# A change to a kernel

A Trainium2 kernel in Tile. Each change is traced through the code before it is run; then its result is given, and at the end why.

## The inputs

From the reference program:

~~~python
D_MODEL = 2048
BATCH = 1
SEQ = 256
DEPTH = 1
HEAD_DIM = 64
N_MIXERS = 4
HEADS_PER_MIXER = 8
GROUP_WIDTH = HEADS_PER_MIXER * HEAD_DIM
MIX_WIDTH = N_MIXERS * GROUP_WIDTH
N_HEADS_TOTAL = N_MIXERS * HEADS_PER_MIXER
SCALE = HEAD_DIM ** -0.5
REL_BUCKETS = 32
REL_MAX_DIST = 2048
DILATED_CONFIGS = ((128, 1), (512, 4), (2048, 16))
SWA_WINDOW = 128
SWA_KV_HEADS = 2
MOBA_BLOCK = 256
MOBA_TOPK = 3
NSA_KV_HEADS = 2
NSA_CMP_BLOCK = 32
NSA_CMP_STRIDE = 16
NSA_CMP_HIDDEN = 128
NSA_SLC_BLOCK = 64
NSA_SLC_TOPN = 16
NSA_WINDOW = 512
BAND_BLOCK = 128
QUERY_CHUNK = 64
N_EXPERTS = 16
N_EXPERT_GROUPS = 4
TOPK_GROUPS = 1
TOPK_EXPERTS = 2
D_EXPERT = 512
NORM_EPS = 1e-6
NEG_INF = -1e30
KV_B = SWA_KV_HEADS * HEAD_DIM
KV_D = NSA_KV_HEADS * HEAD_DIM
IN_COLS = sum(IN_SIZES)
kernel_name = "hybrid_parallel_heads_moe"
_drawn_inputs = setup_inputs
def setup_inputs(seed: int = 0) -> dict:
    key = jax.random.key(seed)
    ks = jax.random.split(key, 24)
    f32 = jnp.float32
    def nrm(k, shape, sc):
        return jax.random.normal(k, shape, f32) * sc
    D, E, F = D_MODEL, N_EXPERTS, D_EXPERT
    cin = NSA_CMP_BLOCK * HEAD_DIM
    return {
        "x": nrm(ks[0], (BATCH, SEQ, D), 1.0),
        "c": nrm(ks[1], (BATCH, D), 1.0),
        "rel_bias": nrm(ks[2], (REL_BUCKETS, N_HEADS_TOTAL), 0.5),
        "router_w": nrm(ks[3], (D, E), D ** -0.5),
        "router_bias": nrm(ks[4], (E,), 0.01),
        "norm1_g": 1.0 + nrm(ks[5], (DEPTH, D), 0.02),
        "norm2_g": 1.0 + nrm(ks[6], (DEPTH, D), 0.02),
        "ada_w": nrm(ks[7], (DEPTH, D, 6 * D), 0.3 * D ** -0.5),
        "ada_b": nrm(ks[8], (DEPTH, 6 * D), 0.02),
        "w_in": nrm(ks[9], (DEPTH, D, IN_COLS), D ** -0.5),
        "nsa_pe_k": nrm(ks[10], (DEPTH, NSA_CMP_BLOCK, HEAD_DIM), 0.5),
        "nsa_pe_v": nrm(ks[11], (DEPTH, NSA_CMP_BLOCK, HEAD_DIM), 0.5),
        "nsa_cmp_w1_k": nrm(ks[12], (DEPTH, cin, NSA_CMP_HIDDEN), cin ** -0.5),
        "nsa_cmp_w2_k": nrm(ks[13], (DEPTH, NSA_CMP_HIDDEN, HEAD_DIM), NSA_CMP_HIDDEN ** -0.5),
        "nsa_cmp_w1_v": nrm(ks[14], (DEPTH, cin, NSA_CMP_HIDDEN), cin ** -0.5),
        "nsa_cmp_w2_v": nrm(ks[15], (DEPTH, NSA_CMP_HIDDEN, HEAD_DIM), NSA_CMP_HIDDEN ** -0.5),
        "sinks": nrm(ks[16], (DEPTH, HEADS_PER_MIXER), 0.5),
        "mix_norm_g": 1.0 + nrm(ks[17], (DEPTH, N_MIXERS, GROUP_WIDTH), 0.02),
        "w_out": nrm(ks[18], (DEPTH, MIX_WIDTH, D), MIX_WIDTH ** -0.5),
        "exp_w_gate": nrm(ks[19], (DEPTH, E, D, F), D ** -0.5),
        "exp_w_up": nrm(ks[20], (DEPTH, E, D, F), D ** -0.5),
        "exp_w_down": nrm(ks[21], (DEPTH, E, F, D), F ** -0.5),
        "final_g": 1.0 + nrm(ks[22], (D,), 0.02),
    }
def setup_inputs(seed=0):
    import zlib
    import numpy as np
    out = dict(_drawn_inputs(seed))
    spreads = {}
    factors = {'norm1_g': 8.0,
     'norm2_g': 5.009,
     'nsa_pe_k': 5.829,
     'nsa_cmp_w2_k': 2.691,
     'sinks': 35.458,
     'mix_norm_g': 8.0,
     'final_g': 8.109}
    for name, (base, spread) in spreads.items():
        noise = np.random.default_rng([zlib.crc32(name.encode()), seed]).standard_normal(out[name].shape)
        drawn = base * np.exp(spread * noise) if base else spread * noise
        out[name] = __import__('jax').numpy.asarray(drawn.astype(out[name].dtype))
    for name, factor in factors.items():
        out[name] = (out[name] * factor).astype(out[name].dtype)
    return out
~~~

## The kernel

This version passes the check below. Parts that the changes do not touch are left out, as marked.

~~~python
import math
from contextlib import ExitStack
import ml_dtypes
import numpy as np
import concourse.bass as bass
import concourse.tile as tile
from concourse import mybir
from concourse._compat import with_exitstack
F32 = mybir.dt.float32
F32R = mybir.dt.float32r
BF = mybir.dt.bfloat16
I32 = mybir.dt.int32
AF = mybir.ActivationFunctionType
OP = mybir.AluOpType
AX = mybir.AxisListType
PSUM = bass.MemoryType.PSUM
D = 2048
S = 256
KC = D // 128
NE = 16
NP = NE // 2
F = 512
CAP = 64
VEC = {(n, b) for n in ("sc2", "g2") for b in range(4)}
TAIL = [("g2", b) for b in range(4)]
NEG = -1e30
EPS = 1e-6
TINY = float(np.finfo(np.float32).tiny)
MIX = {"A": 0, "B": 1, "C": 2, "D": 3}
# ... lines 30 to 36 stand in the diff
    dist = np.maximum(d, 0)
    with np.errstate(divide="ignore"):
        large = 16 + (np.log(np.maximum(dist, 1).astype(np.float32) / np.float32(16))
                      / np.float32(math.log(2048 / 16)) * np.float32(16)).astype(np.int32)
    bucket = np.where(dist < 16, dist, np.minimum(large, 31))
    onehot = ((np.arange(32)[:, None] == bucket[None, :]) & (d >= 0)[None, :]).astype(np.float32)
    count = ((d >= 0) & (d <= 128)).astype(int) + ((d >= 0) & (d % 4 == 0) & (d <= 512)) \
        + ((d >= 0) & (d % 16 == 0) & (d <= 2048))
    rows = [count == 0, (d < 0) | (d > 127), d < 0] + [count == 2] * 3 + [count == 3] * 3
    line = np.concatenate([onehot] * 3 + [np.stack(rows).astype(np.float32)]).astype(bf)
    extra = np.zeros((9, 32), np.float32)
    extra[0, 0:8] = NEG
    extra[1, 8:16] = NEG
# ... lines 50 to 58 left out
    ident = np.eye(128, dtype=np.float32)
# ... lines 60 to 69 left out
    iota = np.broadcast_to(np.arange(64, dtype=np.float32), (128, 64))
    consts = np.concatenate(
        [ident, upper, selm, sel24, ok.reshape(128, 32), cadd.reshape(128, 32), iota], axis=1)
    return {"k_line": line, "k_extra": extra, "k_const": np.ascontiguousarray(consts.astype(np.float32))}
class Slot:
    def __init__(self, pool, tag, parts, bufs):
        self.pool, self.tag, self.parts, self.bufs = pool, tag, parts, bufs
        self.given = self.done = 0
    def take(self, name):
        if self.given == 0:
            self.tile = self.pool.tile([128, UNIT * self.parts], F32, name=name, tag=self.tag, bufs=self.bufs)
        part = self.tile[:, UNIT * self.given:UNIT * self.given + UNIT]
        self.given += 1
        return part
class Stream:
    def __init__(self, nc, units, limit):
        self.nc, self.units, self.pos, self.limit = nc, units, 0, limit
        self.free, self.live = [], {}
    def add_slots(self, pool, names, parts=1, bufs=None):
        self.free += [s for n in names for s in [Slot(pool, n, parts, bufs)] for _ in range(parts)]
        self.pump()
    def pump(self):
        while self.free and self.pos < len(self.units):
            key, load = self.units[self.pos]
            if self.pos == self.limit:
                self.free = [s for s in self.free if s.parts == 1]
                self.limit = -1
                continue
            if key is None:
                load()
                self.pos += 1
                continue
            slot = self.free.pop(0)
            t = slot.take("u" + "".join(c for c in str(key) if c.isalnum()))
# ... lines 104 to 109 stand in the diff
        slot = self.live.pop(key)[1]
        slot.done += 1
        if slot.done == slot.parts:
            slot.given = slot.done = 0
            if slot.parts == 1 or self.limit >= 0:
                self.free += [slot] * slot.parts
        self.pump()
@with_exitstack
def hybrid_trunk_kernel(
    ctx: ExitStack, tc: tile.TileContext,
    x, ada_w, ada_b, w_in, w1k, w1v, w_out, exp_w_gate, exp_w_up, exp_w_down, final_g,
    pack_rows, pack_rows2, pack_cols, k_line, k_extra, k_const, out,
):
    nc = tc.nc
    V, A, P, G = nc.vector, nc.scalar, nc.tensor, nc.gpsimd
    mm = nc.tensor.matmul
# ... lines 126 to 130 left out
    def ada_units(col, key, n, kn):
        def mk(u):
            return lambda t: nc.sync.dma_start(
                t.rearrange("p (k n) -> p k n", k=kn), adaT[:, kn * u:kn * u + kn, col:col + n])
        return [((key, u), mk(u)) for u in range(KC // kn)]
    wtiles = [("D", "q", 0, 3840), ("D", "q", 1, 4096), ("D", "kdc", 0, 4352), ("D", "ks", 0, 4608),
              ("D", "kw", 0, 4864), ("D", "g", 0, 5120)]
# ... lines 138 to 141 left out
    def win_units(i):
        m, kind, j, col = wtiles[i]
        if kind == "g":
            return [((("w", i), 0), lambda t: nc.sync.dma_start(
                t[:, 0:384].rearrange("p (k n) -> p k n", k=KC), winT[:, :, col:col + 24]))]
        def mk(u):
            return lambda t: nc.sync.dma_start(
                t.rearrange("p (k n) -> p k n", k=4), winT[:, 4 * u:4 * u + 4, col:col + 256])
# ... lines 150 to 157 left out
    def pair_units(p):
# ... lines 159 to 164 left out
        return [((("gu", p), k, g), mkg(k, g)) for k in range(KC) for g in range(2)] \
            + [((("dn", p, n), f), mkd(n, f)) for n in range(4) for f in range(4)]
# ... lines 167 to 179 left out
    units = []
    for j in range(8):
        units += ada_tile(("sc1", j))
        if j == 0:
            units += [(None, lambda t=t: nc.sync.dma_start(xt[:, t, :], x[0, 128 * t:128 * t + 128, :])) for t in range(2)]
        units += [early_unit(2 * j)] + ada_tile(("sh1", j)) + [early_unit(2 * j + 1)]
        if NEARLY > 4 and j % 2:
            units.append(win_units(4)[j // 2])
    nphase0 = len(units)
# ... lines 189 to 198 left out
    for n, key in enumerate(wkeys):
        if n in (0, 2):
            order += [("w1", "kv"[n // 2], u) for u in range(2)]
        order.append(("w",) + key)
        while fi < len(akeys) and fi * (len(wkeys) - 1) < (n + 1) * len(akeys):
            order.append(("a",) + akeys[fi])
            fi += 1
    order += [("a",) + k for k in akeys[fi:]]
    for it in order:
        if it[0] == "w":
            units.append(win_units(it[1][1])[it[2]])
        elif it[0] == "w1":
            units.append(w1_units(it[1], {"k": w1k, "v": w1v}[it[1]])[it[2]])
        else:
            units.append(ada_block(it[1])[it[2]])
    order2, fi = [], 0
    akeys2 = [(k, u) for k in tail for u in range(8)]
    for i in range(32):
        order2.append(("o", i // 8, i % 8))
        while fi < len(akeys2) and fi * 31 < (i + 1) * len(akeys2):
            order2.append(("a",) + akeys2[fi])
            fi += 1
    order2 += [("a",) + k for k in akeys2[fi:]]
    for it in order2:
        units.append(wout_units(it[1])[it[2]] if it[0] == "o" else ada_block(it[1])[it[2]])
    for p in range(NP):
        units += pair_units(p)
    stream = Stream(nc, units, nphase0)
    const = ctx.enter_context(tc.tile_pool(name="const", bufs=1, side="left"))
    psum = ctx.enter_context(tc.tile_pool(name="psum", bufs=1, space=PSUM))
    ring1 = ctx.enter_context(tc.tile_pool(name="ring1", bufs=1, side="left", reuse_waits="tile"))
    attn_ctx = ctx.enter_context(ExitStack())
    attp = attn_ctx.enter_context(tc.tile_pool(name="attp", bufs=1, side="left", reuse_waits="tile"))
    h_ctx = ctx.enter_context(ExitStack())
    hp = h_ctx.enter_context(tc.tile_pool(name="hp", bufs=1, side="right", reuse_waits="tile"))
    def ps(tag, shape, name=None, dt=F32):
        return psum.tile(shape, dt, name=name or tag, tag=tag, bufs={"mm": 2, "S": 2, "PT": 2}.get(tag, 1))
    xt = const.tile([128, 2, D], F32, name="xt")
    rows = attp.tile([128, 128], F32, name="rows", tag="sq", bufs=2)
    nc.sync.dma_start(rows, pack_rows)
    ident = const.tile([128, 128], F32, name="ident")
    nc.sync.dma_start(ident, k_const[:, 0:128])
    kc = const.tile([128, 408], F32, name="kc")
# ... lines 242 to 246 left out
    pkc = const.tile([128, 280], F32, name="pkc")
# ... lines 248 to 251 left out
    A.dma_start(tabs[96:105, :], k_extra)
    stream.add_slots(ring1, [f"r{i}" for i in range(RING)])
    stream.add_slots(attp, ["qk", "qk"], 2, 2)
    ident = ident[:]
    upper, selm, sel24 = kc[:, 0:128], kc[:, 128:256], kc[:, 256:280]
    cok = kc[:, 280:312].rearrange("p (t n) -> p t n", t=2)
    cadd = kc[:, 312:344].rearrange("p (t n) -> p t n", t=2)
    iota = kc[:, 344:408]
    w2s = {"k": pk[:, 0:64], "v": pk[:, 64:128]}
    tab3 = pk[0:96, 128:160]
    rows2 = pk2[:]
    sink, rbias = pkc[:, 0:8], pkc[:, 8:24]
# ... lines 264 to 270 stand in the diff
        s = small([128, n], f"rs_s{n}")
        A.activation(s, v, AF.Sqrt)
        if not newton:
            V.reciprocal(dst, s)
            return
        r = small([128, n], f"rs_r{n}")
        V.reciprocal(r, s)
        t = small([128, n], f"rs_t{n}")
        V.tensor_tensor(t, r, r, OP.mult)
        V.tensor_tensor(t, t, v, OP.mult)
        V.tensor_scalar(t, t, -0.5, 1.5, OP.mult, OP.add)
        V.tensor_tensor(dst, r, t, OP.mult)
    rT = const.tile([128, 128], F32, name="rT")
    pt = ps("ada", [128, 128])
    P.transpose(pt, rows[:], ident)
    V.tensor_copy(rT, pt)
    cT = const.tile([128, 16], F32, name="cT")
    A.activation(cT, pt[:, 0:16], AF.Silu)
    abT, g1n = rT[:, 16:112], rT[:, 112:128]
    cB = const.tile([128, 16, 32], F32, name="cB")
    V.tensor_copy(cB, cT[:].unsqueeze(2).broadcast_to([128, 16, 32]))
    for o in (16, 64):
        V.tensor_scalar(abT[:, o:o + 16], abT[:, o:o + 16], 1.0, None, OP.add)
    gT = const.tile([128, 64], F32, name="gT")
    pt = ps("ada", [128, 64])
    P.transpose(pt, rows2, ident[0:64, 0:64])
# ... lines 297 to 301 left out
    r1 = attp.tile([96, 32], F32, name="tr1")
    V.tensor_copy(t1, tab3)
    V.tensor_tensor(r1, tab3, t1[:], OP.subtract)
    V.tensor_copy(t2, r1)
    V.tensor_tensor(r1, r1[:], t2[:], OP.subtract)
# ... lines 307 to 309 left out
    ssx = const.tile([128, 8], F32, name="ssx")
    vx = const.tile([128, 2], F32, name="vx")
    rx = const.tile([128, 2], F32, name="rx")
    rxb = attp.tile([128, 256], F32, name="rxb", tag="rb", bufs=1)
    xT = attp.tile([128, KC, 256], F32, name="xT", tag="oT")
    def norm1():
        for t in range(2):
            for q in range(4):
                junk = ps("S", [128, 512], name="junk")
                A.activation(junk, xt[:, t, 512 * q:512 * q + 512], AF.Square, accum_out=ssx[:, 4 * t + q:4 * t + q + 1])
        V.tensor_reduce(vx, ssx[:].rearrange("p (t q) -> p t q", t=2), AX.X, OP.add)
        V.tensor_scalar(vx, vx, 1.0 / D, EPS, OP.mult, OP.add)
        rsqrt(rx, vx[:], 2)
        pt = ps("pv", [128, 256])
        for t in range(2):
            dg = small([128, 128], "dg", bufs=2)
            V.tensor_scalar(dg, ident, rx[:, t:t + 1], None, OP.mult)
            mm(pt[:, 128 * t:128 * t + 128], ones[:], dg[:], start=True, stop=True)
        V.tensor_copy(rxb, pt)
    def ada_acc(key, us, acc, kn, width):
        if acc is None:
            acc = ps("ada", [128, width])
        for u in us:
            w = stream.get((key, u)).rearrange("p (k n) -> p k n", k=kn)
# ... lines 334 to 338 left out
        for u in us:
            stream.done((key, u))
# ... lines 341 to 343 left out
        A.copy(ev[:, 0:width], acc)
        return ev
    def ada_acc_v(key, u, acc):
        if acc is None:
            acc = small([128, 512], "ada_ev")
        w = stream.get((key, u)).rearrange("p (k n) -> p k n", k=2)
        for kk in range(2):
# ... lines 351 to 353 left out
            else:
                V.scalar_tensor_tensor(acc, w[:, kk, :], cT[:, k:k + 1], acc[:], OP.mult, OP.add)
        stream.done((key, u))
        return acc
    def ada_cols(ev, n, dst, off, gain=None, one=None, tag="PT"):
# ... lines 359 to 361 left out
        V.tensor_tensor(dst, pc[:], abT[:, off:off + n], OP.add)
        if gain is not None:
            V.tensor_tensor(dst, dst, gain, OP.mult)
    def spread(cols, dst):
        pr = ps("ada", [128, 4, 128], name="ada_r")
        for i in range(4):
            dg = small([128, 128], "dg", bufs=2)
            V.tensor_scalar(dg, ident, cols[:, i:i + 1], None, OP.mult)
            mm(pr[:, i, :], ones[:], dg[:], start=True, stop=True)
        A.copy(dst, pr[:].rearrange("p i n -> p (i n)"))
    A1 = const.tile([128, KC], F32, name="A1")
    B1 = const.tile([128, KC], F32, name="B1")
    A2 = const.tile([128, KC], F32, name="A2")
    B2 = const.tile([128, KC], F32, name="B2")
    g1c = const.tile([128, KC], F32, name="g1c")
    g2c = const.tile([128, KC], F32, name="g2c")
# ... lines 378 to 380 left out
    def bias_tiles(i):
        pb = ps("S", [128, 16, 32])
# ... lines 383 to 386 left out
        (A.copy if i % 2 else V.tensor_copy)(o, pb[:])
# ... lines 388 to 397 left out
    G.memset(zero, 0.0)
# ... lines 399 to 402 left out
    def halves(w, tag="whi", tag2="wlo", pool=None):
        hi = (pool or hp).tile([128, 1024], F32R, name="whi", tag=tag, bufs=2)
        A.copy(hi, w)
        lo = (pool or hp).tile([128, 1024], F32R, name="wlo", tag=tag2, bufs=2)
        V.tensor_tensor(lo, w, hi[:].bitcast(F32), OP.subtract)
        return hi[:], lo[:]
    early = [bank(tag) for tag in ("mm", "mm", "PT", "PT", "S")[:NEARLY]]
    esp = {}
    def early_split(k):
        esp[k] = halves(stream.get(("we", k)))
        stream.done(("we", k))
    def early_mms(k):
        hi, lo = esp.pop(k)
# ... lines 416 to 420 left out
    def early_split5(u):
        esp["5", u] = halves(stream.get((("w", 4), u)), "v", "v", attp)
        stream.done((("w", 4), u))
    def early_mms5(u):
        hi, lo = [a.rearrange("p (k n) -> p k n", k=4) for a in esp.pop(("5", u))]
# ... lines 426 to 430 left out
    def x_transposes(k):
        pt = ps("S", [128, 2, 256], name="xtr")
        for i in range(2):
            for t in range(2):
                P.transpose(pt[:, i, 128 * t:128 * t + 128], xt[:, t, 128 * (k + i):128 * (k + i) + 128], ident)
        V.tensor_tensor(xT[:, k:k + 2, :], pt[:], rxb[:].unsqueeze(1).broadcast_to([128, 2, 256]), OP.mult)
    def hidden(j):
        for k in (2 * j, 2 * j + 1):
            hs = attp.tile([128, 256], F32, name="hs", tag="hs", bufs=2)
            V.tensor_scalar(hs, xT[:, k, :], A1[:, k:k + 1], B1[:, k:k + 1], OP.mult, OP.add)
            A.copy(Hh[:, k, :], hs[:])
            V.tensor_tensor(Hl[:, k, :], hs[:], Hh[:, k, :].bitcast(F32), OP.subtract)
# ... lines 443 to 482 left out
    for i, (m, kind, j, col) in enumerate(wtiles):
        if i < NEARLY:
            continue
        if kind == "g":
            pieces.append((i, 0))
# ... lines 488 to 490 left out
    def split(n):
        key = (("w", pieces[n][0]), pieces[n][1])
        if wtiles[key[0][1]][1] != "g":
            split_out[n] = halves(stream.get(key))
            stream.done(key)
    acc_banks = {}
    def piece_mms(n):
        i, u = pieces[n]
        m, kind, j, col = wtiles[i]
        if kind == "g":
            w = stream.get((("w", i), 0))[:, 0:384].rearrange("p (k n) -> p k n", k=KC)
            o = ps("mm", [128, 256], name="gacc")
# ... lines 503 to 507 left out
            stream.done((("w", i), 0))
            gs = attp.tile([128, 256], F32, name="gs", tag="rb", bufs=1)
            G.memset(gs, 0.0)
# ... lines 511 to 517 left out
            qkv["D"]["g"] = gt
            return
        hv, lv = [a.rearrange("p (k n) -> p k n", k=4) for a in split_out.pop(n)]
        if u == 0:
            acc_banks[i] = bank("mm")
        for cc in range(2):
            o = acc_banks[i][:, cc, :]
            for kk in range(4):
                k = 4 * u + kk
                last = k == KC - 1 and cc == 1
                if kind == "v":
                    ts = slice(128 * cc, 128 * cc + 128)
# ... lines 530 to 536 left out
    def transposed_v(vT, dst):
        pv = ps("PT", [128, 2, 128], name="vtr")
        for t in range(2):
            P.transpose(pv[:, t, :], vT[:, 128 * t:128 * t + 128], ident)
        V.tensor_copy(dst, pv[:])
    def evac(i):
        m, kind, j, col = wtiles[i]
        b = acc_banks.pop(i) if i >= NEARLY else early[i]
        b = [b[:, cc, :] for cc in range(2)]
        q = qkv[m]
        if kind == "q":
            if j == 0:
                q["q"] = new(m, "q", [128, 4, 256])
            A.mul(q["q"][:, 2 * j, :], b[0], 0.125)
            A.mul(q["q"][:, 2 * j + 1, :], b[1], 0.125)
        elif kind == "k":
            if j == 0:
                q["k"] = new(m, "k", [128, 4, 256])
            A.copy(q["k"][:, 2 * j, :], b[0])
            A.copy(q["k"][:, 2 * j + 1, :], b[1])
        elif kind == "v":
            if j == 0:
                q["v"] = new(m, "v", [128, 2, 512])
            A.copy(q["v"][:, 0, 256 * j:256 * j + 256], b[0])
            A.copy(q["v"][:, 1, 256 * j:256 * j + 256], b[1])
        elif kind == "kdc":
            for nm, bb in (("k", b[0]), ("v", b[1])):
                q["c" + nm] = attp.tile([128, 256], F32, name="dc" + nm, tag="dc" + nm)
                (A.copy if nm == "k" else V.tensor_copy)(q["c" + nm], bb)
        else:
# ... lines 567 to 570 left out
            for v in range(2):
                for o in range(2):
                    (A.copy if o == v else V.tensor_copy)(
# ... lines 574 to 578 left out
    def compress():
        q = qkv["D"]
        for nm in "kv":
# ... lines 582 to 584 left out
            for g in range(2):
                for par in range(2):
                    mm(z[64 * par:64 * par + 64, g, :], ident[:, 64 * g:64 * g + 64], src[:, par, :],
                       start=True, stop=True)
            for g in range(2):
                zv = z[:, g, :].rearrange("p (m b) -> p b m", b=8)
                for a in range(2):
                    V.tensor_tensor(blk[:, 8 * a:8 * a + 8, g, :], zv[:, :, a:a + 15],
                                    peT[nm][:, 8 * a:8 * a + 8].unsqueeze(2).broadcast_to([128, 8, 15]), OP.add)
            yield
            hid = ps("pv", [128, 30], name="hid")
            for u in range(2):
                w1 = stream.get(("w1" + nm, u)).rearrange("p (c h) -> p c h", c=8)
# ... lines 598 to 600 left out
                stream.done(("w1" + nm, u))
# ... lines 602 to 604 left out
            if nm == "k":
# ... lines 606 to 609 left out
                G.memset(q["kc"], 0.0)
                for o in range(2):
                    V.tensor_copy(q["kc"][64 * o:64 * o + 64, :, o, :], kp[64 * o:64 * o + 64])
            else:
# ... lines 614 to 619 left out
                G.memset(vc, 0.0)
# ... lines 621 to 624 left out
    def cmp_probs():
        q = qkv["D"]
        sc = ps("S", [128, 2, 4, 32], name="scmp")
# ... lines 628 to 633 left out
        G.memset(pc, 0.0)
        pv = pc[:, :, :, 0:15]
        bc = lambda ap: ap[:, :, 0:15].unsqueeze(2).broadcast_to([128, 2, 8, 15])
        for t in range(2):
            V.tensor_tensor(pv[:, t].rearrange("p (m v) n -> p m v n", v=2),
                            sc[:, t, :, 0:30].rearrange("p m (v n) -> p m v n", v=2),
                            cadd[:, t:t + 1, 0:15].unsqueeze(1).broadcast_to([128, 4, 2, 15]), OP.add)
        st = attp.tile([128, 2, 8], F32, name="cst")
        V.tensor_reduce(st, pv, AX.X, OP.max)
        for t in range(2):
            V.tensor_tensor(pv[:, t], pv[:, t], st[:, t].unsqueeze(2).broadcast_to([128, 8, 15]), OP.subtract)
        yield
        for t in range(2):
            A.activation(pv[:, t], pv[:, t], AF.Exp)
            V.tensor_tensor(pv[:, t], pv[:, t], cok[:, t:t + 1, 0:15].broadcast_to([128, 8, 15]), OP.mult)
        V.tensor_reduce(st, pv, AX.X, OP.add)
        V.tensor_scalar(st, st, TINY, None, OP.max)
        V.reciprocal(st, st)
        V.tensor_tensor(st, st, q["g"][:, :, :, 0], OP.mult)
        for t in range(2):
            V.tensor_tensor(pv[:, t], pv[:, t], st[:, t].unsqueeze(2).broadcast_to([128, 8, 15]), OP.mult)
# ... lines 655 to 657 left out
        for g in range(2):
            for t in range(2):
                P.transpose(pp[:, g, 128 * t:128 * t + 128],
                            pc[:, t, 4 * g:4 * g + 4, :].rearrange("p h n -> p (h n)"), ident)
# ... lines 662 to 664 left out
    def attention(m):
# ... lines 666 to 668 left out
        if m == "D":
            yield from comp
            yield from cmp_probs()
        items = [(t, var) for t in range(4) for var in ((1, 2) if m == "D" else (0,))]
# ... lines 673 to 685 left out
        def scores(n):
            t, var = items[n]
            for v in range(2):
                sp = ps("S", [128, 384])
# ... lines 690 to 697 left out
                V.tensor_tensor_reduce(out=pr[:, 0:128], in0=sp[:, 0:128], in1=Th[:, 128:256], scale=1.0, scalar=-3e38,
                                       op0=OP.add, op1=OP.max, accum_out=mx[:, 0:1])
                V.tensor_tensor_reduce(out=pr[:, 128:384], in0=sp[:, 128:384], in1=Th, scale=1.0, scalar=-3e38,
                                       op0=OP.add, op1=OP.max, accum_out=mx[:, 1:2])
# ... lines 702 to 713 left out
        def normalise(n):
            t, var = items[n]
            for v in range(2):
                pr, den, es = probs[n, v]
                if es is not None:
                    V.tensor_tensor(den, den[:], es[:], OP.add)
                V.reciprocal(den, den)
                if m == "D":
# ... lines 722 to 724 left out
        def transp(n):
            for v in range(2):
                pr = probs.pop((n, v))[0]
                pp = ps("PT", [128, 384])
                for b in range(3):
                    P.transpose(pp[:, 128 * b:128 * b + 128], pr[:, 128 * b:128 * b + 128], ident)
                sb = attp.tile([128, 384], F32, name="probT", tag="probT", bufs=4)
                A.copy(sb, pp[:])
                PTs[n, v] = sb
        def values(n):
# ... lines 735 to 741 left out
            pT = [PTs.pop((n, v)) for v in range(2)]
            for v in range(2):
                if m == "D" and first:
                    h = head(t, v)
                    mm(oh[v], q["vc"][:, h // 4, h % 4, :], q["pcT"][:, h // 4, :], start=True, stop=False)
            for v in range(2):
                mm(oh[v], vtile(t, var, v, 0), pT[v][:, 0:256], start=first and m != "D", stop=False)
            for v in range(2):
                mm(oh[v][:, 128:256], vtile(t, var, v, 1), pT[v][:, 256:384], start=False, stop=last)
            if last:
                o = opv.pop(t)
                s = attp.tile([128, 256], F32, name="sq", tag="sq", bufs=2)
                A.activation(s, o[:], AF.Square)
                A.copy(oT[:, 4 * mi + t, :], o[:])
                sq[t] = s
        ssum = attp.tile([128, 256], F32, name="ssum", tag="dck", bufs=1)
        def sums(t):
            if t == 1:
                V.tensor_tensor(ssum, sq[0][:], sq[1][:], OP.add)
            elif t > 1:
                V.tensor_tensor(ssum, ssum[:], sq[t][:], OP.add)
# ... lines 763 to 777 left out
        mm(pb[:], ones[:], ssum[:], start=True, stop=True)
        V.tensor_scalar(ssum, pb[:], 1.0 / 512, EPS, OP.mult, OP.add)
# ... lines 780 to 791 left out
    def step(r):
        credit[0] += r
        while credit[0] >= 1:
            credit[0] -= 1
            while side and next(side[0], "end") == "end":
                side.pop(0)
    acc_of = {}
    def ada_finish(key, ev, one):
        nm, b = key
        d = slice(4 * b, 4 * b + 4)
        if nm == "sc2":
            ada_cols(ev, 4, A2[:, d], 64 + 4 * b, g2n[:, d], one=one and ones[:, 0:1])
        elif nm == "sh2":
            ada_cols(ev, 4, B2[:, d], 48 + 4 * b, one=one and ones[:, 0:1])
        else:
            ada_cols(ev, 4, (g1c if nm == "g1" else g2c)[:, d], (32 if nm == "g1" else 80) + 4 * b, one=one and ones[:, 0:1])
    late_cols = []
    def ada_item(key, u):
# ... lines 810 to 814 left out
        if u == 7:
            late_cols.append(lambda: ada_finish(key, acc_of.pop(key), vec or None))
# ... lines 817 to 821 left out
    for it in order:
        if it[0] == "w":
            i, u = pieces[pn]
            m = wtiles[i][0]
            for n in (pn, pn + 1):
                if n < len(pieces) and n not in split_out and (("w", pieces[n][0]), pieces[n][1]) in stream.live:
                    split(n)
            while late_cols:
                late_cols.pop(0)()
# ... lines 831 to 833 left out
            step({"D": 0, "C": 1.5, "A": 0.8, "B": 1.3}[m])
            if pn == len(pieces) or wtiles[pieces[pn][0]][0] != m:
                side.append(attention(m))
        elif it[0] == "a":
            ada_item(it[1], it[2])
    while late_cols:
        late_cols.pop(0)()
    h_ctx.close()
    op_ctx = ctx.enter_context(ExitStack())
    ohl = op_ctx.enter_context(tc.tile_pool(name="ohl", bufs=1, side="right", reuse_waits="tile"))
    Oh = ohl.tile([128, KC, 256], F32R, name="Oh")
    Ol = ohl.tile([128, KC, 256], F32R, name="Ol")
    def osplit(m):
        for t in range(4):
            ci = 4 * MIX[m] + t
            A.copy(Oh[:, ci, :], oT[:, ci, :])
            V.tensor_tensor(Ol[:, ci, :], oT[:, ci, :], Oh[:, ci, :].bitcast(F32), OP.subtract)
    while len(side) > 1:
        step(1)
# ... lines 853 to 867 stand in the diff
        G.memset(wr32, 0.0)
        V.tensor_tensor(wr32[:, :, 0:16], wr, A2[:].unsqueeze(2).broadcast_to([128, KC, 16]), OP.mult)
        wb = op.tile([128, KC, 16], F32, name="wb")
        V.tensor_tensor(wb, wr, B2[:].unsqueeze(2).broadcast_to([128, KC, 16]), OP.mult)
        wbs = op.tile([128, 16], F32, name="wbs")
        V.tensor_reduce(wbs, wb[:].rearrange("p k e -> p e k"), AX.X, OP.add)
        rt = ps("pv", [128, 256], name="rt")
    def router_part(n):
        for kk in range(0, 4, 2):
            px = ps("PT", [128, 2, 256])
            for i in range(2):
                k = 4 * n + kk + i
                for t in range(2):
                    P.transpose(px[:, i, 128 * t:128 * t + 128], xt[:, t, 128 * k:128 * k + 128], ident)
            xs = op.tile([128, 2, 256], F32, name="x1T", tag="x1T", bufs=2)
            A.copy(xs, px[:])
            for i in range(2):
                k = 4 * n + kk + i
                j = k % 4
                mm(rt[32 * j:32 * j + 32, :], wr32[:, k, :], xs[:, i, :], start=k < 4, stop=k >= 12,
# ... lines 888 to 892 left out
    for it in order2:
# ... lines 894 to 898 left out
        while late_cols:
            late_cols.pop(0)()
        if i == 6:
            attention_done()
        for ii in (i, i + 1):
            if ii < len(opieces) and ii not in osp and (("o", opieces[ii][0]), opieces[ii][1]) in stream.live:
                key = (("o", opieces[ii][0]), opieces[ii][1])
                osp[ii] = halves(stream.get(key), "whi2", "wlo2", ohl)
                stream.done(key)
        if u == 0:
            banks[n] = [ps("S" if n % 2 else "mm", [128, 512], name="oacc") for _ in range(2)]
        hi, lo = [a.rearrange("p (k n) -> p k n", k=2) for a in osp[i]]
        for kk in range(2):
            ci = 4 * MIX["DCAB"[u // 2]] + 2 * (u % 2) + kk
            for t in range(2):
                three(banks[n][t][:], hi[:, kk, :], lo[:, kk, :], Oh[:, ci, 128 * t:128 * t + 128],
                      Ol[:, ci, 128 * t:128 * t + 128], u == 0 and kk == 0, u == 7 and kk == 1, False)
# ... lines 916 to 923 stand in the diff
                V.tensor_tensor(xt[:, t, cs], xt[:, t, cs], tm[:], OP.add)
                jk = ps("ada", [128, 512], name="jk")
# ... lines 926 to 931 stand in the diff
    v1 = const.tile([128, 2], F32, name="v1")
    V.tensor_reduce(v1, ss1[:], AX.X, OP.add)
    V.tensor_scalar(v1, v1, 1.0 / D, EPS, OP.mult, OP.add)
    rs1 = const.tile([128, 2], F32, name="rs1")
    rsqrt(rs1, v1[:], 2)
    rts = op.tile([128, 256], F32, name="rts")
    V.tensor_copy(rts, rt[:])
    bb = ps("ada", [128, 16], name="bb")
    mm(bb[:], ones[:], wbs[:], start=True, stop=True)
    bsb = op.tile([128, 16], F32, name="bsb")
    V.tensor_copy(bsb, bb[:])
    lg = ps("ada", [128, 2, 16], name="lg")
# ... lines 944 to 949 left out
    for t in range(2):
        V.scalar_tensor_tensor(logit[:, t], lg[:, t], rs1[:, t:t + 1], bsb[:], OP.mult, OP.add)
# ... lines 952 to 954 left out
    V.tensor_tensor(score, aff[:], rbias.unsqueeze(1).broadcast_to(z3), OP.add)
    s4 = score[:].rearrange("p t (g i) -> p t g i", g=4)
    pr6 = rt_("pr6", [128, 2, 4, 6])
    for t in range(2):
        V.tensor_tensor(pr6[:, t, :, 0:3], s4[:, t, :, 0:3], s4[:, t, :, 1:4], OP.add)
        V.tensor_tensor(pr6[:, t, :, 3:5], s4[:, t, :, 0:2], s4[:, t, :, 2:4], OP.add)
        V.tensor_tensor(pr6[:, t, :, 5:6], s4[:, t, :, 0:1], s4[:, t, :, 3:4], OP.add)
    gs4 = rt_("gs4", [128, 2, 4])
    V.tensor_reduce(gs4, pr6[:], AX.X, OP.max)
    def first_max(vals, n, tag):
# ... lines 965 to 967 left out
        V.tensor_tensor(key, vals, mxv[:].unsqueeze(2).broadcast_to([128, 2, n]), OP.is_ge)
        V.scalar_tensor_tensor(key, key[:], -100.0, iota[:, 0:n].unsqueeze(1).broadcast_to([128, 2, n]), OP.mult, OP.add)
        V.tensor_reduce(mxv, key[:], AX.X, OP.min)
        V.tensor_tensor(key, key[:], mxv[:].unsqueeze(2).broadcast_to([128, 2, n]), OP.is_equal)
# ... lines 972 to 974 left out
    V.tensor_scalar(gneg, gsel[:], 1e30, -1e30, OP.mult, OP.add)
    msc = rt_("msc")
    for t in range(2):
        V.tensor_tensor(msc[:, t].rearrange("p (g i) -> p g i", g=4), s4[:, t],
                        gneg[:, t].unsqueeze(2).broadcast_to([128, 4, 4]), OP.add)
    oh1 = first_max(msc[:], 16, "a")
    V.scalar_tensor_tensor(msc, oh1[:], -3e30, msc[:], OP.mult, OP.add)
    oh2 = first_max(msc[:], 16, "b")
    sel = rt_("sel")
    V.tensor_tensor(sel, oh1[:], oh2[:], OP.add)
# ... lines 985 to 987 left out
    V.tensor_reduce(cs_, comb[:], AX.X, OP.add)
    V.reciprocal(cs_, cs_)
    comb2 = const.tile([128, 2, 16], F32, name="comb2")
    V.tensor_tensor(comb2, comb[:], cs_[:].unsqueeze(2).broadcast_to(z3), OP.mult)
    rk = ps("ada", [128, 3, 16], name="rk")
    mm(rk[:, 0, :], upper, sel[:, 0, :], start=True, stop=True)
    mm(rk[:, 1, :], ones[:], sel[:, 0, :], start=True, stop=False)
    mm(rk[:, 1, :], upper, sel[:, 1, :], start=False, stop=True)
    posm = const.tile([128, 2, 16], F32, name="posm")
    V.tensor_scalar(posm, rk[:, 0:2], 1.0, None, OP.add)
    V.tensor_tensor(posm, posm[:], sel[:], OP.mult)
    V.tensor_scalar(posm, posm[:], -1.0, None, OP.add)
    for t in range(2):
        mm(rk[:, 2, :], ones[:], sel[:, t, :], start=t == 0, stop=t == 1)
    most = const.tile([128, 1], F32, name="most")
    V.tensor_reduce(most, rk[:, 2, :], AX.X, OP.max)
    full = const.tile([128, 1], I32, name="full")
    V.tensor_scalar(full, most, float(CAP), None, OP.is_gt)
# ... lines 1006 to 1013 stand in the diff
        V.tensor_tensor(rest, rest[:], comb2[:], OP.mult)
        some = nc.values_load(full[0:1, 0:1], min_val=0, max_val=1)
        with tc.If(some > 0):
            with tc.For_i(0, NE, 1) as e:
                one = bass.ds(e, 1)
                for t in range(2):
                    col = small([128, 1], "wcol")
                    V.tensor_copy(col, rest[:, t, one])
                    dg = small([128, 128], "dg", bufs=2)
                    V.tensor_scalar(dg, ident, rs1[:, t:t + 1], None, OP.mult)
                    hT = ep.tile([128, KC, 128], F32, name="hTo", tag="xg", bufs=1)
                    for k0 in range(0, KC, 4):
                        pg = ps("pv", [128, 4, 128], name="pgo")
                        for i in range(4):
                            mm(pg[:, i, :], xt[:, t, 128 * (k0 + i):128 * (k0 + i) + 128], dg[:], start=True, stop=True)
                        for i in range(4):
                            k = k0 + i
                            A.activation(hT[:, k, :], pg[:, i, :], AF.Identity, bias=B2[:, k:k + 1], scale=A2[:, k:k + 1])
# ... lines 1032 to 1043 stand in the diff
                        P.transpose(hpT[:, f, :], he[:, 128 * f:128 * f + 128], ident)
                    heT = ep.tile([128, 4, 128], F32, name="heTo", tag="heT", bufs=1)
                    V.tensor_copy(heT, hpT[:])
                    for n in range(4):
# ... lines 1048 to 1058 stand in the diff
        oh = ep.tile([128, 2, 2, CAP], F32, name="oh", tag="oh", bufs=2)
        for t in range(2):
            V.tensor_tensor(oh[:, t], iota.unsqueeze(1).broadcast_to([128, 2, CAP]),
                            posm[:, t, 2 * p:2 * p + 2].unsqueeze(2).broadcast_to([128, 2, CAP]), OP.is_equal)
        ohs = ep.tile([128, 2, 2 * CAP], F32, name="ohs", tag="ohs", bufs=2)
        for t in range(2):
            V.tensor_scalar(ohs[:, t], oh[:, t].rearrange("p e s -> p (e s)"), rs1[:, t:t + 1], None, OP.mult)
        sp = ps("ada", [128, 256], name="sp")
        for t in range(2):
            P.transpose(sp[:, 128 * t:128 * t + 128], oh[:, t].rearrange("p e s -> p (e s)"), ident)
        M = ep.tile([128, 256], F32R, name="M", tag="M", bufs=2)
        V.tensor_copy(M, sp[:])
        wp = ps("ada", [128, 2], name="wp")
        for t in range(2):
            mm(wp[:], oh[:, t].rearrange("p e s -> p (e s)"), comb2[:, t, 2 * p:2 * p + 2], start=t == 0, stop=t == 1)
        wsl = ep.tile([128, 1], F32, name="wsl", tag="wsl", bufs=2)
        for e in range(2):
            V.tensor_copy(wsl[64 * e:64 * e + 64], wp[64 * e:64 * e + 64, e:e + 1])
        st[p] = dict(ohs=ohs, M=M, w=wsl)
    def gather(p):
        ohs = st[p]["ohs"]
        xg = ep.tile([128, KC, 128], F32, name="xg", tag="xg", bufs=1)
        for k0 in range(0, KC, 4):
            pg = ps("pv" if k0 % 8 else "ada", [128, 4, 128], name="pg")
            for i in range(4):
                k = k0 + i
                for t in range(2):
                    mm(pg[:, i, :], xt[:, t, 128 * k:128 * k + 128], ohs[:, t, :], start=t == 0, stop=t == 1)
            for i in range(4):
                k = k0 + i
                if i % 2:
                    A.activation(xg[:, k, :], pg[:, i, :], AF.Identity, bias=B2[:, k:k + 1], scale=A2[:, k:k + 1])
                else:
                    V.tensor_scalar(xg[:, k, :], pg[:, i, :], A2[:, k:k + 1], B2[:, k:k + 1], OP.mult, OP.add)
            yield
        st[p]["xg"] = xg
    slots(0)
    overflow()
    run(gather(0))
    ssy = const.tile([128, 2, 4], F32, name="ssy")
    for p in range(NP):
        xg = st[p]["xg"]
# ... lines 1101 to 1106 stand in the diff
                for e in range(2):
                    mm(o[64 * e:64 * e + 64, :], xg[:, k, 64 * e:64 * e + 64], w[:, e, :],
                       start=k == 0, stop=k == KC - 1)
                stream.done(key)
        sg = ep.tile([128, F], F32, name="sg", tag="sg", bufs=1)
# ... lines 1112 to 1120 stand in the diff
        hpT = ps("ada", [128, 4, 128], name="hpT")
        for f in range(4):
            P.transpose(hpT[:, f, :], he[:, 128 * f:128 * f + 128], ident)
        heT = ep.tile([128, 4, 128], F32, name="heT", tag="heT", bufs=1)
        V.tensor_copy(heT, hpT[:])
        def scatter(n, yh, yl):
            for t in range(2):
                o = ps("PT", [128, 512], name="sco")
                ts = slice(128 * t, 128 * t + 128)
                mm(o[:], st[p]["M"][:, ts], yh[:], start=True, stop=False)
                mm(o[:], st[p]["M"][:, ts], yl[:], start=False, stop=True)
                cs = slice(512 * n, 512 * n + 512)
                V.tensor_tensor(y[:, t, cs], y[:, t, cs], o[:], OP.add)
# ... lines 1134 to 1139 stand in the diff
            for f in range(4):
                key = (("dn", p, n), f)
                w = stream.get(key).rearrange("p (e n) -> p e n", e=2)
                for e in range(2):
                    mm(dn[64 * e:64 * e + 64, :], heT[:, f, 64 * e:64 * e + 64], w[:, e, :],
                       start=f == 0, stop=f == 3)
                stream.done(key)
# ... lines 1147 to 1176 stand in the diff
    got = {n: np.ascontiguousarray(inputs[n]) for n in _INS}
    flat = lambda n: np.asarray(inputs[n]).reshape(-1, 128)
    got["pack_rows"] = np.concatenate([flat("c"), flat("ada_b"), flat("norm1_g")])
    got["pack_rows2"] = np.concatenate([flat("norm2_g"), flat("mix_norm_g"), flat("nsa_pe_k"), flat("nsa_pe_v")])
    tab3 = np.zeros((128, 32), np.float32)
    tab3[:96] = np.tile(np.asarray(inputs["rel_bias"]), (3, 1))
    wr = np.asarray(inputs["router_w"]).reshape(KC, 128, NE).transpose(1, 0, 2).reshape(128, KC * NE)
    got["pack_cols"] = np.ascontiguousarray(np.concatenate(
        [np.asarray(inputs["nsa_cmp_w2_k"])[0], np.asarray(inputs["nsa_cmp_w2_v"])[0], tab3,
         np.broadcast_to(np.asarray(inputs["sinks"])[0], (128, 8)),
         np.broadcast_to(np.asarray(inputs["router_bias"]), (128, NE)), wr], axis=1))
    got.update(shape_constants())
    return got
def kernel(**inputs):
# ... lines 1191 to 1194 left out
    for name, a in arrays_of(inputs).items():
        arrays[f"in_{name}_dram"] = a
        args.append(nc.dram_tensor(f"in_{name}_dram", a.shape, mybir.dt.from_np(a.dtype), kind="ExternalInput").ap())
    args.append(nc.dram_tensor("out_0_dram", (1, S, D), F32, kind="ExternalOutput").ap())
# ... lines 1199 to 1202 left out
~~~

## The check

Each version is built for the chip and then run in the instruction-level simulator with its race detector on. The run must end, and the outputs must be finite and agree with the reference within bounds. A version can fail by a data race, a semaphore race, a deadlock, NaN or inf, wrong values, a read of memory that it has not written, or a refusal by the build. The simulator fills memory that was never written with NaN and refuses most reads of bytes that still belong to an earlier tile. Tile gives a tile its slot at its first write; tiles of one tag take their slots in the order in which the code first writes them, while other ready work may be reordered; a deadlock over slots is found when the kernel is built.

## Change 1, to the kernel above

~~~diff
--- before.py
+++ after.py
@@ -30,7 +30,8 @@
 UNIT = 1024
 NEARLY = 5
 RING = 7
-LATE = 19
+LATE = 20
+EXTRA = 5
 def shape_constants():
     bf = ml_dtypes.bfloat16
     d = np.arange(383) - 127
@@ -104,6 +105,9 @@
             load(t)
             self.live[key] = (t, slot)
             self.pos += 1
+    def spare(self, name):
+        assert self.pos == len(self.units)
+        return self.free.pop(0).take(name)
     def get(self, key):
         return self.live[key][0]
     def done(self, key):
@@ -264,7 +268,8 @@
     wr = pkc[:, 24:280].rearrange("p (k e) -> p k e", k=KC)
     ones = const.tile([128, 128], F32, name="ones")
     V.memset(ones, 1.0)
-    ones1 = ones[0:1, :]
+    fg4 = const.tile([4, 512], F32, name="fg4")
+    A.dma_start(fg4, final_g.rearrange("(q n) -> q n", q=4))
     def small(shape, name, dt=F32, bufs=2):
         return const.tile(shape, dt, name=name, tag=name, bufs=bufs)
     def rsqrt(dst, v, n, newton=True):
@@ -853,15 +858,14 @@
     for m in "DCA":
         osplit(m)
     ss1 = const.tile([128, 2, 4], F32, name="ss1")
-    late = op = wr32 = wbs = rt = g2b = None
+    late = op = wr32 = wbs = rt = None
     def attention_done():
-        nonlocal late, op, wr32, wbs, rt, g2b
+        nonlocal late, op, wr32, wbs, rt
         while side:
             step(1)
         osplit("B")
         attn_ctx.close()
         late = ctx.enter_context(tc.tile_pool(name="late", bufs=1, side="left", reuse_waits="tile"))
-        g2b = late.tile([128, D], F32, name="g2b")
         stream.add_slots(late, [f"s{i}" for i in range(LATE)])
         op = op_ctx.enter_context(tc.tile_pool(name="op", bufs=1, side="right", reuse_waits="tile"))
         wr32 = op.tile([128, KC, 32], F32, name="wr32")
@@ -916,8 +920,6 @@
         step(2)
         if u == 7:
             cs = slice(512 * n, 512 * n + 512)
-            g1b = op.tile([128, 512], F32, name="g1b", tag="g1b", bufs=2)
-            spread(g1c[:, 4 * n:4 * n + 4], g1b[:])
             for t in range(2):
                 tm = op.tile([128, 512], F32, name="tm", tag="tm", bufs=2)
                 V.tensor_tensor(tm, banks[n][t][:], g1b[:], OP.mult)
@@ -926,6 +928,9 @@
                 A.activation(jk, xt[:, t, cs], AF.Square, accum_out=ss1[:, t, n:n + 1])
         if u == 1 and n:
             router_part(n - 1)
+        if u == 6:
+            g1b = op.tile([128, 512], F32, name="g1b", tag="g1b", bufs=2)
+            spread(g1c[:, 4 * n:4 * n + 4], g1b[:])
     router_part(3)
     while late_cols:
         late_cols.pop(0)()
@@ -1006,8 +1011,8 @@
     op_ctx.close()
     ep = ctx.enter_context(tc.tile_pool(name="ep", bufs=1, side="right", reuse_waits="tile"))
     y = ep.tile([128, 2, D], F32, name="y")
-    for t in range(2):
-        G.tensor_copy(y[:, t, :], xt[:, t, :])
+    G.memset(y, 0.0)
+    stream.add_slots(ep, [f"e{i}" for i in range(EXTRA)])
     def overflow():
         rest = const.tile([128, 2, 16], F32, name="rest")
         V.tensor_scalar(rest, posm[:], float(CAP), None, OP.is_ge)
@@ -1032,12 +1037,12 @@
                     acc = [ps("mm", [128, 512], name="acco") for _ in range(2)]
                     for k in range(KC):
                         for w_, o in ((exp_w_gate, acc[0]), (exp_w_up, acc[1])):
-                            w = ep.tile([128, 512], F32, name="wo", tag="yo", bufs=2)
+                            w = ep.tile([128, 512], F32, name="wo", tag="ohs", bufs=2)
                             nc.sync.dma_start(w[:].unsqueeze(1), w_[0, one, 128 * k:128 * k + 128, :].rearrange("e p f -> p e f"))
                             mm(o[:], hT[:, k, :], w[:], start=k == 0, stop=k == KC - 1)
                     sg = ep.tile([128, F], F32, name="sgo", tag="sg", bufs=1)
                     A.activation(sg, acc[0][:], AF.Silu)
-                    he = ep.tile([128, F], F32, name="heo", tag="yl", bufs=2)
+                    he = ep.tile([128, F], F32, name="heo", tag="he", bufs=1)
                     V.tensor_tensor(he, acc[1][:], sg[:], OP.mult)
                     hpT = ps("ada", [128, 4, 128], name="hpTo")
                     for f in range(4):
@@ -1048,11 +1053,11 @@
                         cs = slice(512 * n, 512 * n + 512)
                         dn = ps("S", [128, 512], name="dno")
                         for f in range(4):
-                            w = ep.tile([128, 512], F32, name="wo", tag="yo", bufs=2)
+                            w = ep.tile([128, 512], F32, name="wo", tag="ohs", bufs=2)
                             nc.sync.dma_start(w[:].unsqueeze(1), exp_w_down[0, one, 128 * f:128 * f + 128, cs].rearrange("e p f -> p e f"))
                             mm(dn[:], heT[:, f, :], w[:], start=f == 0, stop=f == 3)
-                        yo = ep.tile([128, 512], F32, name="yoo", tag="yh", bufs=2)
-                        V.scalar_tensor_tensor(yo, dn[:], col[:, 0:1], g2b[:, cs], OP.mult, OP.mult)
+                        yo = ep.tile([128, 512], F32, name="yoo", tag="yl", bufs=2)
+                        V.tensor_scalar(yo, dn[:], col[:, 0:1], None, OP.mult)
                         V.tensor_tensor(y[:, t, cs], y[:, t, cs], yo[:], OP.add)
     st = {}
     def slots(p):
@@ -1101,6 +1106,23 @@
         gp = ps("mm", [128, 512], name="gatep")
         up = ps("mm", [128, 512], name="upp")
         for k in range(KC):
+            if p == NP - 1 and k == 12:
+                g2r, fgr = [], []
+                for h in range(2):
+                    g2r.append(stream.spare(f"g2r{h}"))
+                    for b in range(2):
+                        spread(g2c[:, 8 * h + 4 * b:8 * h + 4 * b + 4], g2r[h][:, 512 * b:512 * b + 512])
+                    for t in range(2):
+                        cs = slice(1024 * h, 1024 * h + 1024)
+                        V.tensor_tensor(y[:, t, cs], y[:, t, cs], g2r[h], OP.mult)
+                        V.tensor_tensor(y[:, t, cs], y[:, t, cs], xt[:, t, cs], OP.add)
+                for h in range(2):
+                    fgr.append(stream.spare(f"fgr{h}"))
+                    for b in range(2):
+                        pf = ps("ada", [128, 512], name="pf")
+                        q = 2 * h + b
+                        mm(pf[:], ident[0:4, q:q + 1].broadcast_to([4, 128]), fg4[:], start=True, stop=True)
+                        A.copy(fgr[h][:, 512 * b:512 * b + 512], pf[:])
             for g, o in ((0, gp), (1, up)):
                 key = (("gu", p), k, g)
                 w = stream.get(key).rearrange("p (e f) -> p e f", e=2)
@@ -1112,9 +1134,6 @@
         A.activation(sg, gp[:], AF.Silu)
         he = ep.tile([128, F], F32, name="he", tag="he", bufs=1)
         V.tensor_tensor(he, up[:], sg[:], OP.mult)
-        if p == 0:
-            for b in range(4):
-                spread(g2c[:, 4 * b:4 * b + 4], g2b[:, 512 * b:512 * b + 512])
         if p + 1 < NP:
             slots(p + 1)
             run(gather(p + 1))
@@ -1134,6 +1153,7 @@
                 if p == NP - 1:
                     jk = ep.tile([128, 512], F32, name="jk2", tag="sg", bufs=1)
                     A.activation(jk, y[:, t, cs], AF.Square, accum_out=ssy[:, t, n:n + 1])
+                    V.tensor_tensor(y[:, t, cs], y[:, t, cs], fgr[n // 2][:, 512 * (n % 2):512 * (n % 2) + 512], OP.mult)
         pend = None
         for n in range(4):
             dn = ps("S", [128, 512], name="dn")
@@ -1147,30 +1167,33 @@
             if pend:
                 scatter(*pend)
             cs = slice(512 * n, 512 * n + 512)
-            yo = ep.tile([128, 512], F32, name="yo", tag="yo", bufs=2)
-            V.scalar_tensor_tensor(yo, dn[:], st[p]["w"][:], g2b[:, cs], OP.mult, OP.mult)
             yh = ep.tile([128, 512], F32R, name="yh", tag="yh", bufs=2)
-            A.copy(yh, yo[:])
             yl = ep.tile([128, 512], F32R, name="yl", tag="yl", bufs=2)
-            V.tensor_tensor(yl, yo[:], yh[:].bitcast(F32), OP.subtract)
+            wsl = st[p]["w"][:]
+            if p < NP - 1:
+                A.mul(yh, dn[:], wsl)
+                V.scalar_tensor_tensor(yl, dn[:], wsl, yh[:].bitcast(F32), OP.mult, OP.subtract)
+            else:
+                yo = ep.tile([128, 512], F32, name="yo", tag="he", bufs=1)
+                V.scalar_tensor_tensor(yo, dn[:], wsl, g2r[n // 2][:, 512 * (n % 2):512 * (n % 2) + 512], OP.mult, OP.mult)
+                A.copy(yh, yo[:])
+                V.tensor_tensor(yl, yo[:], yh[:].bitcast(F32), OP.subtract)
             pend = (n, yh, yl)
         scatter(*pend)
         st.pop(p)
-    fgb = ep.tile([128, D], F32, name="fgb", tag="xg", bufs=1)
-    for q in range(4):
-        fgr = ep.tile([1, 512], F32, name="fgr", tag="fgr", bufs=1)
-        G.dma_start(fgr, final_g[512 * q:512 * q + 512].unsqueeze(0))
-        pf = ps("S", [128, 512], name="pf")
-        mm(pf[:], ones1, fgr[:], start=True, stop=True)
-        A.copy(fgb[:, 512 * q:512 * q + 512], pf[:])
     vy = const.tile([128, 2], F32, name="vy")
     V.tensor_reduce(vy, ssy[:], AX.X, OP.add)
     V.tensor_scalar(vy, vy, 1.0 / D, EPS, OP.mult, OP.add)
     ry = const.tile([128, 2], F32, name="ry")
     rsqrt(ry, vy[:], 2)
     for t in range(2):
-        V.scalar_tensor_tensor(y[:, t, :], y[:, t, :], ry[:, t:t + 1], fgb[:], OP.mult, OP.mult)
-        (A if t else nc.sync).dma_start(out[0, 128 * t:128 * t + 128, :], y[:, t, :])
+        for h in range(2):
+            cs = slice(1024 * h, 1024 * h + 1024)
+            if t:
+                A.mul(y[:, t, cs], y[:, t, cs], ry[:, t:t + 1])
+            else:
+                V.tensor_scalar(y[:, t, cs], y[:, t, cs], ry[:, t:t + 1], None, OP.mult)
+            (A if t else nc.sync).dma_start(out[0, 128 * t:128 * t + 128, cs], y[:, t, cs])
 _INS = ['x', 'ada_w', 'ada_b', 'w_in', 'nsa_cmp_w1_k', 'nsa_cmp_w1_v', 'w_out',
         'exp_w_gate', 'exp_w_up', 'exp_w_down', 'final_g']
 def arrays_of(inputs):
~~~

### Trace

1. Hunks, in order.
- LATE goes from 19 to 20, and EXTRA = 5 is new.
- `spare` pops a free stream slot without a unit.
- `ones1` goes; `fg4` [4,512] in const is loaded on the ACT queue.
- `g2b` (8 KiB in late) goes.
- `g1b` and its `spread` (PSUM tag "ada") move from u == 7 to the end of u == 6.
- `y` starts at zero instead of `xt`, and five ep slots e0..e4 join the stream.
- In overflow, `wo` moves to tag "ohs", `heo` to "he", `yoo` to "yl", and the g2b factor goes.
- At p = 7, k = 12, a new block fills `g2r` and `fgr` and forms y*g2 + xt.
- The p = 0 g2b spread goes.
- `scatter` at p = 7 also multiplies by fgr.
- `yh` and `yl` are formed straight from `dn` for p < 7, and through `yo` (tag "he") at p = 7.
- The tail loses fgb, and the final scaling is done in halves.

2. Does `assert self.pos == len(self.units)` hold, and are four slots free? After the limit only one-part slots remain: 7 ring + 20 late + 5 ep = 32. A pair has 16*2 = 32 gu units and 4*4 = 16 dn units, 48 in all. At p = 7, before k = 12 is read, 24 gu units are done, so 24 units remain. `pump` runs after every `done` and fills while slots are free; 24 < 32, so all 24 are live, pos is at the end and 8 slots are free. Four pops leave 4. `done` set `given` to 0, so `take` makes a fresh tile on the slot's tag. Later `done` calls append slots, but no unit is left to load.

3. Can a spare tile's first write wait on something later? The slot popped had its unit finished by `stream.done(key)`, written after its last matmul. Every reader of the old tile therefore precedes the spare in the code. The old tile's release needs nothing from g2r or fgr, so there is no cycle.

4. PSUM in the new block: `spread` takes tag "ada" (one buffer) four times, then `pf` takes it four times, each evacuated by `A.copy` before the next. The open groups `gp` and `up` sit on tag "mm", and two live tiles do not share a bank, so a start=True in "ada" clears no bits of theirs. Other "ada" users are `hpT`, later, and slots(7) and gather(7), finished during p = 6.

5. Operand of `pf`: `ident[0:4, q:q+1].broadcast_to([4, 128])` is [4,128] with step 0 along the free dimension, partitions 0-3. The moving operand `fg4` is [4,512], also on 0-3. The output is sum_k ident[k,q]*fg4[k,n] = fg4[q,n] on all 128 rows. For h=1, b=1, q is 3, giving final_g[1536:2048], placed at fgr[1][:, 512:1024]. The partition dimension comes from dim 0 alone, as the Trainium skill's SBUF page requires; it states no rule against a zero element step. The 512 fp32 output fits one bank. `fg4` is filled whole by one DMA, 4*512 = 2048 elements.

6. Arithmetic of y. For p = 0..6 and overflow, y gathers w*dn without g2. The scatters of p = 6 end with `scatter(*pend)` before p = 7 begins. At k = 12, columns 0..1023 and then 1024..2047 get `y*g2r` and `+ xt`. The p = 7 `yo` is dn*w*g2r[n//2] at offset 512*(n%2), so n = 3 reads g2r[1][:, 512:1024], which g2c[:, 12:16] filled. The sum is xt + g2*moe, as before. The `Square` with accum_out stands before the fgr multiply, so ssy sees the unscaled row, and Tile's tracked read-then-write holds the multiply back. The tail applies ry only. The values agree.

7. `A.mul(yh, dn[:], wsl)` takes a [128,1] pointer scale, which ACTIVATE allows. `V.scalar_tensor_tensor(yl, dn[:], wsl, yh..., mult, subtract)` has one PSUM input and one SBUF input, both starting at partition 0, so neither the zero-read rule nor the quadrant hang applies. It gives dn*w - yh, the proper remainder. ScalarE and VectorE both read bank dn; Tile serialises a same-bank pair of two engines within a tile.

8. `yo` on tag "he", one buffer: at p = 7 `he` is last read by the four transposes into hpT, before n = 0. Each yo is read by `A.copy(yh)` and the subtraction for yl before the next yo. yh and yl have two buffers: scatter(n-1) is written before yh of n, so at most two are live.

9. The sharpest tag question: `slots(0)` writes `ohs` (tag "ohs", bufs=2), and `run(gather(0))` reads it after `overflow()`. Inside overflow, `wo` cycles on that same tag. Only one of two buffers can be had there. In the k loop each `wo` is loaded, read by one matmul and dead before the next DMA is needed, so one buffer suffices. The down loop is the same: f = 0 load and matmul, then f = 1. Would the second wo demand the buffer held by ohs? Slots come from a free pool rather than by fixed rotation, so it takes the one just released. The live ohs is not overwritten. The tag grows to 2048 bytes each, the largest tile. `heo` and `yoo` meet no live tile of their tags, since he and yl first appear after overflow.

10. g1b at u == 6: for n = 0, i = 6, `attention_done()` runs at the top of that trip, so `op` exists before `op.tile`. The reader is u = 7 of the same n. g1c was filled by items whose `late_cols` drained before `h_ctx.close()`, provided g1 is not in `tail`; that line is left out, while `TAIL` lists only g2. Two buffers serve n and n+1.

11. Space in the ep phase, in bytes.
- ep: y 16384, e slots 20480, xg 8192, oh 2048, ohs 4096, M 2048, wsl 64, sg 2048, he 2048, heT 2048, yh 4096, yl 4096, together 67648.
- late is 81920 and ring1 is 28672.
- Visible or inferred const: xt 16384, ada_ev 4096, cB 2048, fg4 2048, kc 1632, pkc 1120, dg 1024 and the small ones, about 32000.

The sum is near 210240 of about 212,800. Several const tiles are in left-out lines, so the total cannot be closed; about 2.5 KiB is visible slack. The attention phase grows by fg4's 2 KiB, and its total cannot be formed. The wout phase shrinks by 2 KiB net.

12. Are new reads written first? `G.memset(y, 0.0)` covers all of y before overflow or any scatter. g2r and fgr are each written in both 512 halves before use. `g2c` is complete, since late_cols drains after order2. The tail halves cover 0..2047 for both t, and each DMA follows its multiply by a tracked dependency.

13. Weighing: no printed line gives a fault. The riskiest new access is the overflow's `wo` on the tag of a live `ohs`, closed by allocation from the free pool and by each wo dying at its single `mm`. What remains is a build refusal over the tight space sum, or over the zero-step stationary operand. The forecast is a pass.

Verdict before the run: it passes the check (chance of passing: 81 in 100).

### Result

The version deadlocked.

~~~text
DeadlockException: Deadlock detected!
Tile oh_7722 (needed by I-7723, InstTensorTensor from kernel.py::1066) is waiting for a slot of tag 'oh' (without tag= or offset=, a tile's tag is its name) of pool 'ep' (bufs=2); all of that tag's slots are held by oh_7068, oh_7395.
Tile wo_6495 (needed by I-6439, BassTileConditionalBlock from kernel.py::1021) is waiting for a slot of tag 'ohs' of pool 'ep' (bufs=2); only 1 of that tag's slots is held (by ohs_6408), but this control-flow block can't start until as many are free as its body uses.
Tile udn000_6938 (needed by I-6939, InstDMACopy from kernel.py::167) is waiting for a slot of tag 's15' of pool 'late' (bufs=1); all of that tag's slots are held by ugu000_5899.
Tile udn001_6942 (needed by I-6943, InstDMACopy from kernel.py::167) is waiting for a slot of tag 's18' of pool 'late' (bufs=1); all of that tag's slots are held by ugu001_5905.
Tile udn002_6946 (needed by I-6947, InstDMACopy from kernel.py::167) is waiting for a slot of tag 's17' of pool 'late' (bufs=1); all of that tag's slots are held by ugu010_5921.
Tile udn003_6950 (needed by I-6951, InstDMACopy from kernel.py::167) is waiting for a slot of tag 'r3' of pool 'ring1' (bufs=1); all of that tag's slots are held by ugu011_5927.
Tile udn010_6954 (needed by I-6955, InstDMACopy from kernel.py::167) is waiting for a slot of tag 's19' of pool 'late' (bufs=1); all of that tag's slots are held by ugu020_5943.
Tile udn011_6958 (needed by I-6959, InstDMACopy from kernel.py::167) is waiting for a slot of tag 'r6' of pool 'ring1' (bufs=1); all of that tag's slots are held by ugu021_5949.
Tile udn012_6962 (needed by I-6963, InstDMACopy from kernel.py::167) is waiting for a slot of tag 'r4' of pool 'ring1' (bufs=1); all of that tag's slots are held by ugu030_5965.
Tile udn013_6966 (needed by I-6967, InstDMACopy from kernel.py::167) is waiting for a slot of tag 'r1' of pool 'ring1' (bufs=1); all of that tag's slots are held by ugu031_5971.
[cut]
~~~

## Trying a fix

The second line of the message is the root: `wo_6495` needs tag 'ohs' (bufs=2), one of whose slots is held by `ohs_6408`, and the control-flow block cannot start until as many are free as its body uses. `slots(0)` writes `ohs` before `overflow()`, and its reader, `gather(0)`, stands after it. The body uses two slots, so block and reader wait on each other. The change set this off by moving both `wo` tiles from "yo" to "ohs"; step 9 wrongly took one free buffer as enough. The 'oh', 's15' and ring lines plausibly follow from the stalled gather and matmuls; the message is cut. Two slots that are free at entry are needed. Tag "yh" supplies them: bufs=2, 2048 bytes, first used by the experts after overflow. `heo`, `yoo`, `hTo`, `sgo` and `heTo` meet no live tile.

~~~diff
--- before.py
+++ after.py
@@ -1038,5 +1038,5 @@
                     for k in range(KC):
                         for w_, o in ((exp_w_gate, acc[0]), (exp_w_up, acc[1])):
-                            w = ep.tile([128, 512], F32, name="wo", tag="ohs", bufs=2)
+                            w = ep.tile([128, 512], F32, name="wo", tag="yh", bufs=2)
                             nc.sync.dma_start(w[:].unsqueeze(1), w_[0, one, 128 * k:128 * k + 128, :].rearrange("e p f -> p e f"))
                             mm(o[:], hT[:, k, :], w[:], start=k == 0, stop=k == KC - 1)
@@ -1054,5 +1054,5 @@
                         dn = ps("S", [128, 512], name="dno")
                         for f in range(4):
-                            w = ep.tile([128, 512], F32, name="wo", tag="ohs", bufs=2)
+                            w = ep.tile([128, 512], F32, name="wo", tag="yh", bufs=2)
                             nc.sync.dma_start(w[:].unsqueeze(1), exp_w_down[0, one, 128 * f:128 * f + 128, cs].rearrange("e p f -> p e f"))
                             mm(dn[:], heT[:, f, :], w[:], start=f == 0, stop=f == 3)
~~~

At entry to the block no `yh` tile has been written, so both slots are free, and they are released before the first expert's `yh`. `yoo` stays on "yl", so the down loop does not share its slots. Tag "ohs" shrinks back to 1024 bytes per buffer, which takes 2048 bytes off the ep total. What remains is a fault that the deadlock hid, in the late block of spares or in the values; the trace's arithmetic speaks against one. Chance of passing: 90 in 100.

The patched version passed the check.

The run confirms that both retagged `wo` lines remove the deadlock and that the rest of the change passes with them; the patched version was not run on a chip. The patch cures the fault for the check and gives up no part of the change. Moving `slots(0)` behind `overflow()` would also leave both "ohs" slots free at entry, but would give up its place ahead of the block.

## Why change 1 failed

The deciding rule stands in the message: a control-flow block starts only when as many slots of a tag are free as its body uses. The return edge comes from the code: `gather(0)` cannot overtake the block, because its `xg` shares the one-slot tag "xg" with the body's `hTo`, whose first write comes earlier. Before the change, tag "yo" protected `wo`, since no `yo` tile was live at block entry.

On a chip. The build stops while the instructions are being ordered, so no program exists and nothing reaches a chip.

The trace in hindsight. Step 9 failed. It found the live `ohs` and said "Only one of two buffers can be had there", then closed with "so one buffer suffices" and "it takes the one just released". That assumed slots are granted one by one inside the body. The printed `with tc.If(some > 0):` around the loops makes the body one scheduling unit, so its demand is met at entry.

The step also never asked whether `gather(0)` could run first, although the tag that `hTo` and `xg` share is printed with bufs=1.

Step 13 repeated the same closing as its main assurance, and its "no printed line gives a fault" is false: the retagged `wo` lines, `tc.If` and the order of `slots(0)`, `overflow()` and `gather(0)` are all printed. Step 3's "so there is no cycle" covers only the spare tiles and is not contradicted. The counts in step 2 (24 live, 8 free) recount correctly, and so do step 11's totals for ep, late and ring1. Step 9's treatment of `heo` and `yoo` holds, and the patched version keeps both tags.

To carry over. When tiles inside a control-flow block, such as a `tc.If` body, are retagged, take the slots of that tag that stay held across the whole block from its `bufs`, and compare what is left with the number the body uses, without counting on a held slot coming free inside it. Then check whether the holder's readers are themselves kept behind the block, for instance by another shared one-slot tag.
